# A change to a kernel

A Trainium2 kernel in Tile for eight cores. Each change is traced through the code before it is run; then its result is given, and at the end why.

## The inputs

From the reference program:

~~~python
D_MODEL = 1024
BATCH = 1
SEQ = 512
DEPTH = 1
LRU_WIDTH = D_MODEL // 2
LRU_BLOCKS = 8
LRU_BLOCK = LRU_WIDTH // LRU_BLOCKS
CONV_WIDTH = 4
LRU_C = 8.0
NSA_HEADS = 8
HEAD_DIM = 64
NSA_WIDTH = NSA_HEADS * HEAD_DIM
NSA_KV_HEADS = 2
NSA_GROUP = NSA_HEADS // NSA_KV_HEADS
KV_WIDTH = NSA_KV_HEADS * HEAD_DIM
N_BRANCH = 3
CMP_STRIDE = 16
CMP_BLOCK = 2 * CMP_STRIDE
CMP_HIDDEN = 256
SEL_BLOCK = 64
SEL_TOPK = 16
WINDOW = 512
Q_BLOCK = 128
SEL_Q_CHUNK = 16
MIX_WIDTH = LRU_WIDTH + NSA_WIDTH
IN_SPLITS = (LRU_WIDTH, LRU_WIDTH, NSA_WIDTH, KV_WIDTH, KV_WIDTH, KV_WIDTH, KV_WIDTH, KV_WIDTH, KV_WIDTH, N_BRANCH * NSA_HEADS, NSA_WIDTH)
IN_WIDTH = sum(IN_SPLITS)
ATTN_SCALE = HEAD_DIM ** -0.5
NEG_INF = -1e30
FORCE = 1e6
EPS = 1e-6
kernel_name = 'hymba_rglru_nsa_alibi_adaln_block'
~~~

The reference program's inputs, by name, type and shape, before any split over the cores:

~~~text
x: bfloat16 [1, 512, 1024]
c: bfloat16 [1, 1024]
w_ada: bfloat16 [1, 1024, 3072]
b_ada: bfloat16 [1, 3072]
norm_g: bfloat16 [1, 1024]
w_in: bfloat16 [1, 1024, 2840]
conv_w: bfloat16 [1, 4, 512]
conv_b: bfloat16 [1, 512]
w_rg_a: bfloat16 [1, 8, 64, 64]
b_rg_a: bfloat16 [1, 512]
w_rg_x: bfloat16 [1, 8, 64, 64]
b_rg_x: bfloat16 [1, 512]
lru_lambda: bfloat16 [1, 512]
cmp_pos_k: bfloat16 [1, 32, 64]
cmp_w1_k: bfloat16 [1, 2048, 256]
cmp_w2_k: bfloat16 [1, 256, 64]
cmp_pos_v: bfloat16 [1, 32, 64]
cmp_w1_v: bfloat16 [1, 2048, 256]
cmp_w2_v: bfloat16 [1, 256, 64]
g_q: bfloat16 [1, 64]
g_k_cmp: bfloat16 [1, 64]
g_k_slc: bfloat16 [1, 64]
g_k_win: bfloat16 [1, 64]
g_out_lru: bfloat16 [1, 512]
g_out_nsa: bfloat16 [1, 512]
w_out: bfloat16 [1, 1024, 1024]
~~~

## The kernel

This version passes the check below. Parts that the changes do not touch are left out, as marked.

~~~python
# ... lines 1 to 5 stand in the diff
F32 = mybir.dt.float32
FR = mybir.dt.float32r
OP = mybir.AluOpType
AF = mybir.ActivationFunctionType
# ... lines 10 to 15 stand in the diff
        "b_ada": (None, ALL),
        "conv_w": (None, None, ALL),
        "conv_b": (None, ALL),
        "w_rg_a": (None, ALL, None, None),
        "b_rg_a": (None, ALL),
        "w_rg_x": (None, ALL, None, None),
        "b_rg_x": (None, ALL),
        "lru_lambda": (None, ALL),
        "cmp_w1_k": (None, None, ("core_b", "hbm")),
        "cmp_w1_v": (None, None, ("core_b", "hbm")),
        "g_out_lru": (None, ALL),
        "g_out_nsa": (None, ALL),
    }
def kernel(tc, ins, outs):
    nc = tc.nc
    out = outs[0]
    V, S, G, PE = nc.vector, nc.scalar, nc.gpsimd, nc.tensor
    def act(o, i, f, bias=None, scale=None, accum=None):
        kw = {}
        if bias is not None:
            kw["bias"] = bias
        if scale is not None:
            kw["scale"] = scale
        if accum is not None:
            kw["accum_out"] = accum
        return S.activation(out=o, in_=i, func=f, **kw)
    def ts(o, i, s1, s2, op0, op1=None):
        if op1 is None:
            return V.tensor_scalar(out=o, in0=i, scalar1=s1, scalar2=None, op0=op0)
        return V.tensor_scalar(out=o, in0=i, scalar1=s1, scalar2=s2, op0=op0, op1=op1)
    def tt(o, a, b, op):
        return V.tensor_tensor(out=o, in0=a, in1=b, op=op)
    def stt(o, a, s, b, op0, op1):
        return V.scalar_tensor_tensor(out=o, in0=a, scalar=s, in1=b, op0=op0, op1=op1)
    def mm(o, l, r, start, stop, skip=False):
        if skip:
            return PE.matmul(out=o, lhsT=l, rhs=r, start=start, stop=stop, skip_group_check=True)
        return PE.matmul(out=o, lhsT=l, rhs=r, start=start, stop=stop)
    with (
        tc.sbuf_pool(name="sb", bufs=1) as sb,
        tc.sbuf_pool(name="wk", bufs=3) as wk,
        tc.psum_pool(name="pt", bufs=2) as pt,
        tc.psum_pool(name="pm", bufs=6) as pm,
    ):
        ALLENG = {mybir.EngineType.SP, mybir.EngineType.Pool, mybir.EngineType.PE, mybir.EngineType.Activation, mybir.EngineType.DVE}
# ... lines 61 to 64 left out
        gnr = sb.tile([128, 64], BF, name="gnr")
# ... lines 66 to 70 left out
        w_vz = sb.tile([128, 8, 216], BF, name="w_vz")
# ... lines 72 to 74 left out
        wol = sb.tile([128, 4, 1024], BF, name="wol")
        won = sb.tile([128, 4, 1024], BF, name="won")
        wg = sb.tile([128, 2, 128], BF, name="wg")
        xr = sb.tile([128, 512], BF, name="xr")
# ... lines 79 to 82 left out
        idf = sb.tile([128, 128], F32, name="idf")
        def tpose(o, i, n):
            PE.transpose(o, i, idn[0:n, 0:n])
        def tposef(o, i, n):
            PE.transpose(o, i, idf[0:n, 0:n])
        cau = sb.tile([128, 128], BF, name="cau")
        cmk = sb.tile([128, 4, 31], BF, name="cmk")
        val = sb.tile([128, 4], F32, name="val")
        slp = sb.tile([128, 8], F32, name="slp")
        slc = sb.tile([128, 1], F32, name="slc")
        ones = sb.tile([128, 128], BF, name="ones")
        zer = sb.tile([128, 64], BF, name="zer")
        qkT = sb.tile([65, 3, 512], FR, name="qkT")
        kcT = sb.tile([65, 32], FR, name="kcT")
# ... lines 97 to 99 left out
        epst = sb.tile([128, 1], F32, name="epst")
# ... lines 101 to 105 left out
        modf = mod[:].rearrange("p a b -> p (a b)")
        hT = sb.tile([128, 8, 512], BF, name="hT")
# ... lines 108 to 111 left out
        VN = ["conv_b", "b_rg_a", "b_rg_x", "lru_lambda", "g_q", "g_k_slc", "g_k_win", "g_k_cmp", "g_out_lru"]
        def vload(eng, nm):
            n = 4 + VN.index(nm)
            eng.dma_start(out=vecs[n:n + 1], in_=ins[nm][0].unsqueeze(0).unsqueeze(0).to_broadcast([1, 2, 64]))
        def sumsq(eng, i, lo, hi, o):
            junk = wk.tile([128, 1024], BF, name="junk")
            if eng is S:
                act(junk[:, lo:hi], xt[:, i, lo:hi], AF.Square, accum=o)
            else:
                V.scalar_tensor_tensor(out=junk[:, lo:hi], in0=xt[:, i, lo:hi], scalar=1.0, in1=xt[:, i, lo:hi], op0=OP.mult, op1=OP.mult, accum_out=o)
        def rstd(i, n):
            act(rsx[:, i:i + n], ssx[:, i:i + n], AF.Ln, bias=epst[:], scale=1.0 / 1024)
            act(rsx[:, i:i + n], rsx[:, i:i + n], AF.Exp, scale=-0.5)
        def xdiag(i):
            ts(dgx[:, i, :], idn[:], rsx[:, i:i + 1], None, OP.mult)
# ... lines 127 to 131 left out
        S.preload_act_table_set("natural_log_exp_and_others")
        S.dma_start(out=rows[0:8, :], in_=ins["norm_g"][0].rearrange("(r p) -> r p", p=128))
        S.dma_start(out=rows[8:11, :], in_=ins["b_ada"][0].rearrange("(r p) -> r p", p=128))
# ... lines 135 to 147 left out
        G.memset(idn[:], 0.0)
        G.affine_select(out=idn[:], in_=idn[:], compare_op=OP.not_equal, fill=1.0, base=0, pattern=[[-1, 128]], channel_multiplier=1)
        for h in range(8):
            G.memset(slp[:, h:h + 1], 2.0 ** (-(h + 1)))
        G.memset(epst[:], EPS)
        G.memset(al[0:64, 0:1], 0.0)
        G.iota(al[64:65, :], pattern=[[1, 512]], base=-256, channel_multiplier=0, allow_small_or_imprecise_dtypes=True)
        G.iota(alc[64:65, :], pattern=[[16, 31]], base=31 - 256, channel_multiplier=0, allow_small_or_imprecise_dtypes=True)
        G.dma_start(out=vecs[0:4], in_=ins["conv_w"][0].unsqueeze(1).to_broadcast([4, 2, 64]))
        for nm in VN[:7]:
            vload(G, nm)
        G.memset(wg[:], 0.0)
        ts(c1[:], cT[:], -1.0, 80.0, OP.mult, OP.min)
        act(c1[:], c1[:], AF.Exp)
        ts(c1[:], c1[:], 1.0, None, OP.add)
        V.reciprocal(out=c1[:], in_=c1[:])
        tt(c1[:], c1[:], cT[:], OP.mult)
        V.tensor_copy(out=sc[:, :, 0], in_=c1[:])
        tt(sc[:, :, 1], c1[:], sc[:, :, 0], OP.subtract)
        V.tensor_copy(out=idf[:], in_=idn[:])
        V.tensor_copy(out=slc[:], in_=slp[:, bass.ds(pdv, 1)])
        for b in (0, 1):
            ts(qkT[64:65, b, :], al[64:65, :], slc[64:65, :], None, OP.mult)
        ts(kcT[:, 31:32], al[0:65, 0:1], 0.0, None, OP.mult)
        ts(kcT[64:65, 0:31], alc[64:65, :], slc[64:65, :], None, OP.mult)
        with tc.collective(replica_groups=GROUPS, shared_outs=[mod[:]], sems=1) as cc:
            (rs,) = cc.sems
# ... lines 175 to 178 left out
            pmod = pt.tile([128, 512], F32, name="tp")
            for k in range(8):
                if k == 4:
                    ptr = pt.tile([128, 1024], BF, name="tp")
# ... lines 183 to 188 left out
            n = cc.remote_dma_broadcast_einops(mod[:], modm[:], remote_sem=rs, repeat="R p f -> S p R f")
            cc.wait_inc(rs, n, acquire=[mod[:]])
        px = [pm.tile([128, 512], F32, name="mm") for _ in range(6)] + [pt.tile([128, 512], F32, name="tp") for _ in range(2)]
        sumsq(S, 0, 0, 1024, ssx[:, 0:1])
        sumsq(V, 1, 0, 1024, ssx[:, 1:2])
        V.tensor_copy(out=w_l[0:1, 0, 0, 0:1], in_=ssx[0:1, 1:2])
# ... lines 195 to 223 left out
        G.dma_start(out=posr[0:16, :], in_=ins["cmp_pos_k"][0].rearrange("(a b) d -> a (b d)", b=2))
        G.dma_start(out=posr[16:32, :], in_=ins["cmp_pos_v"][0].rearrange("(a b) d -> a (b d)", b=2))
        G.dma_start(out=gnr[:], in_=ins["g_out_nsa"][0].unsqueeze(0).to_broadcast([128, 64]))
        G.tensor_scalar(out=qkT[64:65, 2, :], in0=al[64:65, :], scalar1=0.0, scalar2=1.0, op0=OP.mult, op1=OP.add)
        G.memset(val[:], 1.0)
        G.affine_select(out=val[:], in_=val[:], compare_op=OP.is_ge, fill=0.0, base=-31, pattern=[[128, 4]], channel_multiplier=1)
        G.memset(cmk[:], 0.0)
        G.affine_select(out=cmk[:], in_=cmk[:], compare_op=OP.is_ge, fill=NEG, base=-31, pattern=[[128, 4], [-16, 31]], channel_multiplier=1)
# ... lines 232 to 242 left out
        col = {nm: vc_[:, 4 + n:5 + n] for n, nm in enumerate(VN)}
        gqk = sb.tile([64, 3], F32, name="gqk")
        sp8 = sb.tile([128, 1], F32, name="sp8")
        spa = sb.tile([128, 2], F32, name="spa")
        def small_vecs():
            ptv = pt.tile([128, 1024], BF, name="tp")
# ... lines 249 to 259 left out
            ptv = pt.tile([128, 1024], BF, name="tp")
            tpose(ptv[:, 0:32], posr[:], 32)
            V.tensor_copy(out=posc[:], in_=ptv[:, 0:32])
        vv = sb.tile([128, 4, 2, 64], BF, name="vv")
        zz = sb.tile([128, 4, 88], F32, name="zz")
        pqs, rqs, qns, sqs = {}, {}, {}, {}
        def qk_mm(i):
            pqs[i] = pq = pm.tile([128, 512], F32, name="mm")
            for k in range(8):
                mm(pq[:, 0:192], hT[:, k, i * 128:(i + 1) * 128], w_qk[:, k, :], k == 0, k == 7)
        def pq3(i):
            return pqs[i][:, 0:192].rearrange("p (a b) -> p a b", b=64)
        def qk_sq(i):
            sqs[i] = sq = sb.tile([128, 3, 64], F32, name=f"sq{i}")
            act(sq[:], pq3(i), AF.Square)
        def qk_red(i):
            rqs[i] = rq = sb.tile([128, 3], F32, name=f"rq{i}")
            V.tensor_reduce(out=rq[:], in_=sqs[i][:], axis=AX.X, op=OP.add)
# ... lines 278 to 281 left out
        def qk_n(i):
            qns[i] = qn = sb.tile([128, 3, 64], F32, name=f"qn{i}")
            tt(qn[:], pq3(i), rqs[i][:].unsqueeze(2).to_broadcast([128, 3, 64]), OP.mult)
        def qk_t(i):
            pqt = pt.tile([128, 512], F32, name="tp")
# ... lines 287 to 292 left out
            pv = pm.tile([128, 512], F32, name="mm")
# ... lines 294 to 297 left out
        keo = sb.tile([128, 2, 256], BF, name="keo")
        pks = [pm.tile([128, 512], F32, name="mm") for _ in range(2)]
        plx = pm.tile([128, 512], F32, name="mm")
# ... lines 301 to 310 left out
        sg = sb.tile([128, 2, 256], F32, name="sg")
        la = sb.tile([128, 256], F32, name="la")
        av = sb.tile([128, 256], F32, name="av")
        om = sb.tile([128, 256], F32, name="om")
        ix = sb.tile([128, 256], F32, name="ix")
        hs = sb.tile([128, 256], F32, name="hs")
        hl = sb.tile([128, 1], F32, name="hl")
        zc = sb.tile([128, 256], F32, name="zc")
        zs = sb.tile([128, 256], F32, name="zs")
        sqh = sb.tile([128, 4, 2, 64], BF, name="sqh")
        ssl = sb.tile([128, 8], F32, name="ssl")
        yl = sb.tile([64, 8, 64], BF, name="yl")
        yla = sb.tile([128, 4, 64], BF, name="yla")
        sla = sb.tile([128, 8], F32, name="sla")
        box = {}
        def conv(j):
            stt(xc[:] if j < 3 else xcb[:], plx[:, j:j + 256], vc_[:, j:j + 1], xc[:], OP.mult, OP.add)
        def lru_gates_mm():
            box["g"] = pg = pm.tile([128, 2, 256], F32, name="mm")
            for t in range(2):
                mm(pg[:, t, :], wg[:, t, :], xcb[:], True, True)
# ... lines 332 to 338 left out
        def lru_z_mm():
            box["z"] = pz = pm.tile([128, 512], F32, name="mm")
# ... lines 341 to 349 left out
        def lru_ss():
            pss = [pm.tile([128, 512], F32, name="mm") for _ in range(2)]
            for hh in range(2):
                hp = hh * 64
                for s in range(4):
                    mm(pss[hh][:, s:s + 1], sqh[hp:hp + 64, s].rearrange("p a b -> p (a b)"), ones[hp:hp + 64, 0:1], True, True, True)
            for hh in range(2):
                V.tensor_copy(out=ssl[:, hh * 4:hh * 4 + 4], in_=pss[hh][:, 0:4])
# ... lines 358 to 361 left out
        hidE = sb.tile([128, 8, 31], BF, name="hidE")
        def mlp_mm():
            pb = pm.tile([128, 512], F32, name="mm")
# ... lines 365 to 367 left out
            ph = pm.tile([128, 512], F32, name="mm")
            for j in range(16):
                for kv, w1 in ((0, w1k), (1, w1v)):
                    mm(ph[kv * 64:kv * 64 + 64, 0:31], w1[:, j, :], keo[:, kv, j:j + 241:8], j == 0, j == 15)
            V.tensor_copy(out=hb[:], in_=pb[:, 0:1])
            ts(z[:], ph[:, 0:31], hb[:], None, OP.add)
        def gelu_a():
            tt(ga[:], z[:], z[:], OP.mult)
            ts(ga[:], ga[:], 0.044715, 1.0, OP.mult, OP.add)
            stt(ga[:], ga[:], -1.5957691216057308, z[:], OP.mult, OP.mult)
            ts(ga[:], ga[:], 80.0, None, OP.min)
            act(ga[:], ga[:], AF.Exp)
        def gelu_b():
            ts(ga[:], ga[:], 1.0, None, OP.add)
            V.reciprocal(out=ga[:], in_=ga[:])
            tt(hid[:], ga[:], z[:], OP.mult)
        sz = sb.tile([128, 4, 88], F32, name="sz")
        gl = sb.tile([128, 4, 3], F32, name="gl")
        zn = sb.tile([128, 4, 64], F32, name="zn")
        def sig3(o, i):
            act(o, i, AF.Exp, scale=-1.0)
            act(o, o, AF.Ln, bias=1.0)
            act(o, o, AF.Exp, scale=-1.0)
        su4 = sb.tile([128, 4, 2], F32, name="su4")
        cf4 = sb.tile([128, 4, 2], F32, name="cf4")
        o4 = sb.tile([128, 4, 64], F32, name="o4")
        yb4 = sb.tile([128, 4, 64], BF, name="yb4")
        ssn4 = sb.tile([128, 4], F32, name="ssn4")
        yn = sb.tile([64, 8, 64], BF, name="yn")
        yna = sb.tile([128, 4, 64], BF, name="yna")
        ssn = sb.tile([128, 8], F32, name="ssn")
        sna = sb.tile([128, 8], F32, name="sna")
        pss_, nms, pes, pts, pTs, pavs = {}, {}, {}, {}, {}, {}
        def a_s(i, b):
            nk = (i + 1) * 128
            pss_[i, b] = ps = pm.tile([128, 512], F32, name="mm")
            mm(ps[:, 0:nk], qkT[:, 2, i * 128:(i + 1) * 128], qkT[:, b, 0:nk], True, False, True)
            mm(ps[:, nk - 128:nk], idn[:], cau[:], False, True, True)
        def a_max(i, b):
            nk = (i + 1) * 128
            nms[i, b] = nm = sb.tile([128, 1], F32, name=f"nm{i}{b}")
            V.tensor_reduce(out=nm[:], in_=pss_[i, b][:, 0:nk], axis=AX.X, op=OP.max, negate=True)
        def a_exp(i, b):
            nk = (i + 1) * 128
            pes[i, b] = pe = sb.tile([128, 512], BF, name=f"pe{i}{b}")
            act(pe[:, 0:nk], pss_[i, b][:, 0:nk], AF.Exp, bias=nms[i, b][:], accum=su4[:, i, b:b + 1])
        def a_t(i, b):
            pts[i, b] = ptt = pt.tile([128, 1024], BF, name="tp")
            for j in range(i + 1):
                tpose(ptt[:, j * 128:(j + 1) * 128], pes[i, b][:, j * 128:(j + 1) * 128], 128)
        def a_cp(i, b, eng):
            nk = (i + 1) * 128
            pTs[i, b] = pT = sb.tile([128, 512], BF, name=f"pT{i}{b}")
            if eng is V:
                V.tensor_copy(out=pT[:, 0:nk], in_=pts[i, b][:, 0:nk])
            else:
                act(pT[:, 0:nk], pts[i, b][:, 0:nk], AF.Copy)
        def a_cf(i):
            V.reciprocal(out=cf4[:, i], in_=su4[:, i])
            tt(cf4[:, i], cf4[:, i], gl[:, i, 1:3], OP.mult)
        def a_av(i, b):
            if b == 0:
                pavs[i] = pm.tile([128, 512], F32, name="mm")
            for j in range(i + 1):
                mm(pavs[i][:, b * 64:(b + 1) * 64], pTs[i, b][:, j * 128:(j + 1) * 128], vv[:, j, b, :], b == 0 and j == 0, j == i, True)
        def a_o(i, first=None):
            if first is None:
                act(o4[:, i], pavs[i][:, 0:64], AF.Copy, scale=cf4[:, i, 0:1])
            else:
                stt(o4[:, i], pavs[i][:, 0:64], cf4[:, i, 0:1], first, OP.mult, OP.add)
            stt(o4[:, i], pavs[i][:, 64:128], cf4[:, i, 1:2], o4[:, i], OP.mult, OP.add)
        def a_sq(i):
            osq = sb.tile([128, 64], F32, name=f"osq{i}")
            act(osq[:], o4[:, i], AF.Square, accum=ssn4[:, i:i + 1])
        def a_y(i, n):
            tt(yb4[:, i:i + n], o4[:, i:i + n], zn[:, i:i + n], OP.mult)
        def a_yt(i, n, eng):
            pyt = pt.tile([128, 1024], BF, name="tp")
            for j in range(n):
                tpose(pyt[0:64, j * 128:(j + 1) * 128], yb4[:, i + j], 128)
            dst = yn[:, 2 * i:2 * i + 2 * n, :].rearrange("p a b -> p (a b)")
            if eng is V:
                V.tensor_copy(out=dst, in_=pyt[0:64, 0:128 * n])
            else:
                act(dst, pyt[0:64, 0:128 * n], AF.Copy)
        hsel = sb.tile([128, 4, 31], BF, name="hsel")
        vcm = sb.tile([31, 64], BF, name="vcm")
        ksq = sb.tile([31, 64], F32, name="ksq")
        kss = sb.tile([31, 1], F32, name="kss")
        kcn = sb.tile([31, 64], F32, name="kcn")
        cm = sb.tile([128, 4], F32, name="cm")
        ce = sb.tile([128, 4, 31], F32, name="ce")
        cp = sb.tile([128, 4, 31], BF, name="cp")
        cpT = sb.tile([31, 512], BF, name="cpT")
        oc = sb.tile([128, 4, 64], F32, name="oc")
        def c_kv():
            V.tensor_copy(out=hsel[:], in_=hidE[:, bass.ds((pdv // 4) * 4, 4), :])
            box["k"] = pkc = pm.tile([128, 512], F32, name="mm")
            for q in range(4):
                mm(pkc[0:31, 0:64], hsel[0:64, q, :], w2[0:64, q, :], q == 0, q == 3)
            box["v"] = pvc = pm.tile([128, 512], F32, name="mm")
            for q in range(4):
                mm(pvc[0:31, 0:64], hsel[64:128, q, :], w2[64:128, q, :], q == 0, q == 3)
            act(ksq[:], pkc[0:31, 0:64], AF.Square, accum=kss[:])
            act(kss[:], kss[:], AF.Ln, bias=epst[0:31], scale=1.0 / 64)
            act(kss[:], kss[:], AF.Exp, scale=-0.5)
        def c_kn():
            V.tensor_copy(out=vcm[:], in_=box["v"][0:31, 0:64])
            ts(kcn[:], box["k"][0:31, 0:64], kss[:], None, OP.mult)
        def c_kt():
            pct = pt.tile([128, 512], F32, name="tp")
            tposef(pct[0:64, 0:31], kcn[:], 31)
            ts(kcT[0:64, 0:31], pct[0:64, 0:31], gqk[:, 2:3], None, OP.mult)
        def c_s():
            psc = pm.tile([128, 512], F32, name="mm")
            box["s"] = pscv = psc[:, 0:128].rearrange("p (a b) -> p a b", a=4)
            for i in range(4):
                mm(pscv[:, i, :], qkT[:, 2, i * 128:(i + 1) * 128], kcT[:], True, False, True)
                mm(pscv[:, i, 0:31], idn[:], cmk[:, i, :], False, True, True)
        def c_max():
            V.tensor_reduce(out=cm[:], in_=box["s"][:, :, 0:31], axis=AX.X, op=OP.max)
            tt(ce[:], box["s"][:, :, 0:31], cm[:].unsqueeze(2).to_broadcast([128, 4, 31]), OP.subtract)
            act(cp[:], ce[:], AF.Exp)
        def c_t():
            box["t"] = pcp = pt.tile([128, 1024], BF, name="tp")
            for i in range(4):
                tpose(pcp[0:31, i * 128:(i + 1) * 128], cp[:, i, :], 128)
        def c_sum():
            V.tensor_reduce(out=cm[:], in_=cp[:], axis=AX.X, op=OP.add)
            V.reciprocal(out=cm[:], in_=cm[:])
            tt(cm[:], cm[:], val[:], OP.mult)
            tt(cm[:], cm[:], gl[:, :, 0], OP.mult)
        def c_cp():
            act(cpT[:], box["t"][0:31, 0:512], AF.Copy)
        def c_av():
            box["c"] = pcv = pm.tile([128, 512], F32, name="mm")
            for i in range(4):
                mm(pcv[:, i * 64:(i + 1) * 64], cpT[:, i * 128:(i + 1) * 128], vcm[:], i == 0, True, True)
        def c_oc():
            tt(oc[:], box["c"][:, 0:256].rearrange("p (a b) -> p a b", a=4), cm[:].unsqueeze(2).to_broadcast([128, 4, 64]), OP.mult)
        gb = sb.tile([128, 512], F32, name="gb")
        rl = sb.tile([128, 1], F32, name="rl")
# ... lines 510 to 517 stand in the diff
            for k in range(8):
                hp = (k // 4) * 64
                mm(pgb[hp:hp + 64, (k % 4) * 128:(k % 4) * 128 + 128], ones[:, 0:64], dgg[:, k, :], True, True, True)
            act(gb[:], pgb[:], AF.Copy)
        def rowrms(o, src):
            V.tensor_reduce(out=o, in_=src, axis=AX.X, op=OP.add)
            act(o, o, AF.Ln, bias=epst[:], scale=1.0 / 512)
            act(o, o, AF.Exp, scale=-0.5)
        def outproj(y, w):
            p = pm.tile([128, 512], F32, name="mm")
            for r in range(4):
                for hh in range(2):
                    mm(p[hh * 64:hh * 64 + 64, :], y[:, r, :], w[:, r, hh * 512:(hh + 1) * 512], r == 0, r == 3)
            return p
        box2 = {}
        def opencoll(outs_, k):
            box2["cm"] = cmgr = tc.collective(replica_groups=GROUPS, shared_outs=outs_, sems=k)
            box2["cc"] = cmgr.__enter__()
        def uncoll():
            box2["cm"].__exit__(None, None, None)
        for k in range(3):
            cmp_mm(k)
        mm(plx[0:64, 0:3], zer[:, 0:64], zer[:, 0:3], True, False, True)
        for k in range(3):
            lx_mm(k)
        for k in range(3, 8):
            cmp_mm(k)
            lx_mm(k)
        nc.sync.dma_start(out=w2[0:64], in_=ins["cmp_w2_k"][0].rearrange("(q p) c -> p q c", p=64))
        nc.sync.dma_start(out=w2[64:128], in_=ins["cmp_w2_v"][0].rearrange("(q p) c -> p q c", p=64))
        for hh in range(2):
            nc.sync.dma_start(out=xr[hh * 64:hh * 64 + 64, :], in_=ins["x"][0, bass.ds(psp * 64, 64), hh * 512:(hh + 1) * 512])
# ... lines 550 to 640 stand in the diff
        act(av[:], la[:], AF.Exp)
# ... lines 642 to 651 stand in the diff
        n = cc.remote_dma_broadcast_einops(hidE[:], hid[:], remote_sem=cc.sems[0], repeat="R p f -> S p R f")
# ... lines 653 to 832 stand in the diff
        a_y(0, 2)
        a_sq(0)
        a_sq(1)
        pyt01 = pt.tile([128, 1024], BF, name="tp")
        for j in range(2):
            tpose(pyt01[0:64, j * 128:(j + 1) * 128], yb4[:, 0 + j], 128)
        act(yn[:, 0:4, :].rearrange("p a b -> p (a b)"), pyt01[0:64, 0:256], AF.Copy)
        pss = pm.tile([128, 512], F32, name="mm")
        for h in range(2):
            mm(pss[:, h * 4:h * 4 + 4], sel[:, h].rearrange("p a b -> p (a b)"), ssn4[:], h == 0, True, True)
        V.tensor_copy(out=ssn[:].rearrange("p (i h) -> p h i", h=2), in_=pss[:, 0:8].rearrange("p (h i) -> p h i", h=2))
        cc = box2["cc"]
        n1 = cc.remote_dma_broadcast_einops(yna[:], yn[:], remote_sem=cc.sems[0], rearrange="R (p q) S f -> S (R p) q f", sizes={"q": 4})
        n2 = cc.remote_dma_broadcast_einops(sna[:].unsqueeze(2), ssn[:].unsqueeze(2), remote_sem=cc.sems[1], rearrange="R p S f -> S p R f")
# ... lines 847 to 861 stand in the diff
~~~

## The check

Each version is built for the chip and then run in the instruction-level simulator with its race detector on. The run must end, and the outputs must be finite and agree with the reference within bounds. A version can fail by a data race, a semaphore race, a deadlock, NaN or inf, wrong values, a read of memory that it has not written, or a refusal by the build. The simulator fills memory that was never written with NaN and refuses most reads of bytes that still belong to an earlier tile. Tile gives a tile its slot at its first write; tiles of one tag take their slots in the order in which the code first writes them, while other ready work may be reordered; a deadlock over slots is found when the kernel is built.

## Change 1, to the kernel above

~~~diff
--- before.py
+++ after.py
@@ -1,5 +1,6 @@
 from concourse import mybir
 import concourse.bass as bass
+from concourse.libnrt import PhysicalAddress, get_dma_mask_from_physical, logical_to_physical_core_id
 GROUPS = [list(range(8))]
 ALL = ("core_a", "core_b", "hbm")
 BF = mybir.dt.bfloat16
@@ -10,6 +11,9 @@
 AX = mybir.AxisListType
 NEG = -1e30
 EPS = 1e-6
+NQ = 1
+QW = 512 // NQ
+NE = 2
 def input_shard_spec():
     return {
         "w_ada": (None, None, ALL),
@@ -510,8 +514,8 @@
         rn = sb.tile([128, 1], F32, name="rn")
         base = sb.tile([128, 512], F32, name="base")
         f1 = sb.tile([128, 512], F32, name="f1")
-        res = sb.tile([128, 512], BF, name="res")
-        rall = sb.tile([128, 8, 512], BF, name="rall")
+        ress = [sb.tile([128, QW], BF, name=f"res{q}") for q in range(NQ)]
+        ralls = [sb.tile([128, 8, QW], BF, name=f"rall{q}") for q in range(NQ)]
         dgg = sb.tile([128, 8, 128], BF, name="dgg")
         def gate_rows():
             pgb = pm.tile([128, 512], F32, name="mm")
@@ -550,91 +554,91 @@
         nc.sync.dma_start(out=wol[:], in_=ins["w_out"][0, 0:512, :].rearrange("(p q) c -> p q c", q=4))
         ptv = pt.tile([128, 1024], BF, name="tp")
         tpose(ptv[:, 0:13], vecs[0:13].rearrange("a b c -> a (b c)"), 13)
+        act(keo[:, 1, :], pks[1][:, 0:256], AF.Copy)
+        opencoll([hidE[:]], 1)
+        qk_mm(2)
         act(keo[:, 0, :], pks[0][:, 0:256], AF.Copy)
-        opencoll([hidE[:]], 1)
-        qk_mm(0)
-        act(keo[:, 1, :], pks[1][:, 0:256], AF.Copy)
         V.tensor_copy(out=vc_[:, 0:13], in_=ptv[:, 0:13])
         stt(spa[:, 1:2], col["lru_lambda"], -1.0, col["lru_lambda"], OP.mult, OP.max)
         ts(spa[:, 0:1], col["lru_lambda"], -1.0, 0.0, OP.mult, OP.max)
         act(xc[:], plx[:, 0:256], AF.Identity, bias=col["conv_b"], scale=vc_[:, 0:1])
         ts(gqk[:], vc_[0:64, 9:12], col["g_q"][0:64], 0.125, OP.mult, OP.mult)
         qk_mm(1)
-        G.tensor_scalar(out=dgg[:, 2, :], in0=idf[:], scalar1=modf[:, 18:19], scalar2=None, op0=OP.mult)
+        G.tensor_scalar(out=dgg[:, 6, :], in0=idf[:], scalar1=modf[:, 22:23], scalar2=None, op0=OP.mult)
         act(spa[:, 1:2], spa[:, 1:2], AF.Exp, scale=-1.0)
         act(spa[:, 1:2], spa[:, 1:2], AF.Ln, bias=1.0)
         conv(1)
-        qk_sq(0)
-        G.tensor_scalar(out=dgg[:, 1, :], in0=idf[:], scalar1=modf[:, 17:18], scalar2=None, op0=OP.mult)
+        qk_sq(2)
+        G.tensor_scalar(out=dgg[:, 5, :], in0=idf[:], scalar1=modf[:, 21:22], scalar2=None, op0=OP.mult)
         ptp = pt.tile([128, 1024], BF, name="tp")
         tpose(ptp[:, 0:32], posr[:], 32)
         conv(2)
-        qk_mm(3)
+        qk_mm(0)
         qk_sq(1)
         V.tensor_copy(out=posc[:], in_=ptp[:, 0:32])
+        G.tensor_scalar(out=dgg[:, 7, :], in0=idf[:], scalar1=modf[:, 23:24], scalar2=None, op0=OP.mult)
+        conv(3)
+        qk_mm(3)
+        tt(sp8[:], spa[:, 0:1], spa[:, 1:2], OP.add)
+        qk_red(1)
+        G.tensor_scalar(out=dgg[:, 2, :], in0=idf[:], scalar1=modf[:, 18:19], scalar2=None, op0=OP.mult)
+        qk_sq(0)
+        ts(sp8[:], sp8[:], -8.0, None, OP.mult)
+        qk_red(2)
+        act(rqs[1][:], rqs[1][:], AF.Ln, bias=epst[:], scale=1.0 / 64)
+        lru_gates_mm()
+        G.tensor_scalar(out=dgg[:, 1, :], in0=idf[:], scalar1=modf[:, 17:18], scalar2=None, op0=OP.mult)
+        qk_red(0)
+        act(rqs[1][:], rqs[1][:], AF.Exp, scale=-0.5)
+        qk_sq(3)
+        pv2 = pm.tile([128, 512], F32, name="mm")
+        for k in range(8):
+            mm(pv2[:, 0:216], hT[:, k, 256:384], w_vz[:, k, :], k == 0, k == 7)
+        ts(sg[:, 0, :], box["g"][:, 0, :], col["b_rg_a"], -40.0, OP.add, OP.max)
+        act(rqs[0][:], rqs[0][:], AF.Ln, bias=epst[:], scale=1.0 / 64)
         G.tensor_scalar(out=dgg[:, 4, :], in0=idf[:], scalar1=modf[:, 20:21], scalar2=None, op0=OP.mult)
-        conv(3)
-        qk_mm(2)
-        tt(sp8[:], spa[:, 0:1], spa[:, 1:2], OP.add)
-        qk_red(0)
-        G.tensor_scalar(out=dgg[:, 5, :], in0=idf[:], scalar1=modf[:, 21:22], scalar2=None, op0=OP.mult)
-        qk_sq(3)
-        ts(sp8[:], sp8[:], -8.0, None, OP.mult)
-        qk_red(1)
-        act(rqs[0][:], rqs[0][:], AF.Ln, bias=epst[:], scale=1.0 / 64)
-        lru_gates_mm()
-        G.tensor_scalar(out=dgg[:, 3, :], in0=idf[:], scalar1=modf[:, 19:20], scalar2=None, op0=OP.mult)
+        act(rqs[2][:], rqs[2][:], AF.Ln, bias=epst[:], scale=1.0 / 64)
+        ts(sg[:, 1, :], box["g"][:, 1, :], col["b_rg_x"], -40.0, OP.add, OP.max)
+        act(rqs[0][:], rqs[0][:], AF.Exp, scale=-0.5)
+        act(rqs[2][:], rqs[2][:], AF.Exp, scale=-0.5)
+        G.tensor_scalar(out=dgg[:, 0, :], in0=idf[:], scalar1=modf[:, 16:17], scalar2=None, op0=OP.mult)
         qk_red(3)
-        act(rqs[0][:], rqs[0][:], AF.Exp, scale=-0.5)
-        qk_sq(2)
-        pv0 = pm.tile([128, 512], F32, name="mm")
-        for k in range(8):
-            mm(pv0[:, 0:216], hT[:, k, 0:128], w_vz[:, k, :], k == 0, k == 7)
-        act(rqs[1][:], rqs[1][:], AF.Ln, bias=epst[:], scale=1.0 / 64)
-        ts(sg[:, 0, :], box["g"][:, 0, :], col["b_rg_a"], -40.0, OP.add, OP.max)
-        G.tensor_scalar(out=dgg[:, 0, :], in0=idf[:], scalar1=modf[:, 16:17], scalar2=None, op0=OP.mult)
-        act(rqs[3][:], rqs[3][:], AF.Ln, bias=epst[:], scale=1.0 / 64)
-        ts(sg[:, 1, :], box["g"][:, 1, :], col["b_rg_x"], -40.0, OP.add, OP.max)
-        act(rqs[3][:], rqs[3][:], AF.Exp, scale=-0.5)
-        act(rqs[1][:], rqs[1][:], AF.Exp, scale=-0.5)
-        G.tensor_scalar(out=dgg[:, 7, :], in0=idf[:], scalar1=modf[:, 23:24], scalar2=None, op0=OP.mult)
-        qk_red(2)
         pb = pm.tile([128, 512], F32, name="mm")
         for j in range(16):
             mm(pb[0:64, 0:1], w1k[:, j, :], posc[:, j:j + 1], j == 0, j == 15)
             mm(pb[64:128, 0:1], w1v[:, j, :], posc[:, 16 + j:17 + j], j == 0, j == 15)
         act(sg[:], sg[:], AF.Exp, scale=-1.0)
-        qk_n(3)
-        G.tensor_scalar(out=dgg[:, 6, :], in0=idf[:], scalar1=modf[:, 22:23], scalar2=None, op0=OP.mult)
+        qk_n(1)
+        G.tensor_scalar(out=dgg[:, 3, :], in0=idf[:], scalar1=modf[:, 19:20], scalar2=None, op0=OP.mult)
         qk_n(0)
         ph = pm.tile([128, 512], F32, name="mm")
         for j in range(16):
             for kv, w1 in ((0, w1k), (1, w1v)):
                 mm(ph[kv * 64:kv * 64 + 64, 0:31], w1[:, j, :], keo[:, kv, j:j + 241:8], j == 0, j == 15)
         act(sg[:], sg[:], AF.Ln, bias=1.0)
-        qk_n(1)
+        qk_n(2)
         V.tensor_copy(out=hb[:], in_=pb[:, 0:1])
-        ts(zz[:, 0, :], pv0[:, 128:216], -40.0, None, OP.max)
+        ts(zz[:, 2, :], pv2[:, 128:216], -40.0, None, OP.max)
         lru_z_mm()
         act(sg[:], sg[:], AF.Exp, scale=-1.0)
         ts(z[:], ph[:, 0:31], hb[:], None, OP.add)
         tt(ga[:], z[:], z[:], OP.mult)
         ts(ga[:], ga[:], 0.044715, 1.0, OP.mult, OP.add)
-        act(rqs[2][:], rqs[2][:], AF.Ln, bias=epst[:], scale=1.0 / 64)
+        act(rqs[3][:], rqs[3][:], AF.Ln, bias=epst[:], scale=1.0 / 64)
         stt(ga[:], ga[:], -1.5957691216057308, z[:], OP.mult, OP.mult)
         G.tensor_tensor(out=ix[:], in0=sg[:, 1, :], in1=xcb[:], op=OP.mult)
         ts(ga[:], ga[:], 80.0, None, OP.min)
-        act(rqs[2][:], rqs[2][:], AF.Exp, scale=-0.5)
+        act(rqs[3][:], rqs[3][:], AF.Exp, scale=-0.5)
         ts(la[:], sg[:, 0, :], sp8[:], -1e-7, OP.mult, OP.min)
-        pqt0 = pt.tile([128, 512], F32, name="tp")
+        pqt2 = pt.tile([128, 512], F32, name="tp")
         for b in (2, 0, 1):
-            tposef(pqt0[0:64, b * 128:(b + 1) * 128], qns[0][:, b, :], 128)
-        act(vv[:, 0], pv0[:, 0:128].rearrange("p (a b) -> p a b", b=64), AF.Copy)
+            tposef(pqt2[0:64, b * 128:(b + 1) * 128], qns[2][:, b, :], 128)
+        act(vv[:, 2], pv2[:, 0:128].rearrange("p (a b) -> p a b", b=64), AF.Copy)
         act(ga[:], ga[:], AF.Exp)
         lru_z_ts()
-        pqt3 = pt.tile([128, 512], F32, name="tp")
+        pqt1 = pt.tile([128, 512], F32, name="tp")
         for b in (2, 0, 1):
-            tposef(pqt3[0:64, b * 128:(b + 1) * 128], qns[3][:, b, :], 128)
+            tposef(pqt1[0:64, b * 128:(b + 1) * 128], qns[1][:, b, :], 128)
         act(om[:], la[:], AF.Exp, scale=2.0)
         ts(ga[:], ga[:], 1.0, None, OP.add)
         V.reciprocal(out=ga[:], in_=ga[:])
@@ -642,10 +646,10 @@
         pv3 = pm.tile([128, 512], F32, name="mm")
         for k in range(8):
             mm(pv3[:, 0:216], hT[:, k, 384:512], w_vz[:, k, :], k == 0, k == 7)
-        qk_n(2)
+        qk_n(3)
         act(om[:], om[:], AF.Ln, bias=1.0, scale=-1.0)
         tt(hid[:], ga[:], z[:], OP.mult)
-        tt(qkT[0:64, 0:2, 384:512], pqt3[0:64, 0:256].rearrange("p (a b) -> p a b", a=2),
+        tt(qkT[0:64, 0:2, 128:256], pqt1[0:64, 0:256].rearrange("p (a b) -> p a b", a=2),
            gqk[:, 0:2].unsqueeze(2).to_broadcast([64, 2, 128]), OP.mult)
         act(zs[:], zc[:], AF.Exp, scale=-1.0)
         cc = box2["cc"]
@@ -653,180 +657,182 @@
         cc.wait_inc(cc.sems[0], n, acquire=[hidE[:]])
         uncoll()
         act(om[:], om[:], AF.Exp, scale=0.5)
-        tt(qkT[0:64, 0:2, 0:128], pqt0[0:64, 0:256].rearrange("p (a b) -> p a b", a=2),
+        tt(qkT[0:64, 0:2, 256:384], pqt2[0:64, 0:256].rearrange("p (a b) -> p a b", a=2),
            gqk[:, 0:2].unsqueeze(2).to_broadcast([64, 2, 128]), OP.mult)
         opencoll([yla[:], sla[:]], 2)
-        pv2 = pm.tile([128, 512], F32, name="mm")
+        pv0 = pm.tile([128, 512], F32, name="mm")
         for k in range(8):
-            mm(pv2[:, 0:216], hT[:, k, 256:384], w_vz[:, k, :], k == 0, k == 7)
+            mm(pv0[:, 0:216], hT[:, k, 0:128], w_vz[:, k, :], k == 0, k == 7)
         act(zs[:], zs[:], AF.Ln, bias=1.0)
         ts(zz[:, 3, :], pv3[:, 128:216], -40.0, None, OP.max)
+        act(qkT[0:64, 2, 256:384], pqt2[0:64, 256:384], AF.Copy)
+        act(zs[:], zs[:], AF.Exp, scale=-1.0)
+        pqt3 = pt.tile([128, 512], F32, name="tp")
+        for b in (2, 0, 1):
+            tposef(pqt3[0:64, b * 128:(b + 1) * 128], qns[3][:, b, :], 128)
+        G.tensor_tensor(out=ix[:], in0=ix[:], in1=om[:], op=OP.mult)
+        act(qkT[0:64, 2, 128:256], pqt1[0:64, 256:384], AF.Copy)
+        ts(zz[:, 0, :], pv0[:, 128:216], -40.0, None, OP.max)
+        act(vv[:, 0], pv0[:, 0:128].rearrange("p (a b) -> p a b", b=64), AF.Copy)
+        stt(zc[:], zc[:], col["g_out_lru"], zs[:], OP.mult, OP.mult)
+        pqt0 = pt.tile([128, 512], F32, name="tp")
+        for b in (2, 0, 1):
+            tposef(pqt0[0:64, b * 128:(b + 1) * 128], qns[0][:, b, :], 128)
+        act(vv[:, 3], pv3[:, 0:128].rearrange("p (a b) -> p a b", b=64), AF.Copy)
         act(qkT[0:64, 2, 384:512], pqt3[0:64, 256:384], AF.Copy)
-        act(zs[:], zs[:], AF.Exp, scale=-1.0)
-        pqt2 = pt.tile([128, 512], F32, name="tp")
-        for b in (2, 0, 1):
-            tposef(pqt2[0:64, b * 128:(b + 1) * 128], qns[2][:, b, :], 128)
-        G.tensor_tensor(out=ix[:], in0=ix[:], in1=om[:], op=OP.mult)
-        act(qkT[0:64, 2, 0:128], pqt0[0:64, 256:384], AF.Copy)
-        ts(zz[:, 2, :], pv2[:, 128:216], -40.0, None, OP.max)
-        act(vv[:, 2], pv2[:, 0:128].rearrange("p (a b) -> p a b", b=64), AF.Copy)
-        stt(zc[:], zc[:], col["g_out_lru"], zs[:], OP.mult, OP.mult)
-        pqt1 = pt.tile([128, 512], F32, name="tp")
-        for b in (2, 0, 1):
-            tposef(pqt1[0:64, b * 128:(b + 1) * 128], qns[1][:, b, :], 128)
-        act(vv[:, 3], pv3[:, 0:128].rearrange("p (a b) -> p a b", b=64), AF.Copy)
-        act(qkT[0:64, 2, 256:384], pqt2[0:64, 256:384], AF.Copy)
-        tt(qkT[0:64, 0:2, 256:384], pqt2[0:64, 0:256].rearrange("p (a b) -> p a b", a=2),
+        tt(qkT[0:64, 0:2, 384:512], pqt3[0:64, 0:256].rearrange("p (a b) -> p a b", a=2),
            gqk[:, 0:2].unsqueeze(2).to_broadcast([64, 2, 128]), OP.mult)
         pv1 = pm.tile([128, 512], F32, name="mm")
         for k in range(8):
             mm(pv1[:, 0:216], hT[:, k, 128:256], w_vz[:, k, :], k == 0, k == 7)
-        act(qkT[0:64, 2, 128:256], pqt1[0:64, 256:384], AF.Copy)
+        act(qkT[0:64, 2, 0:128], pqt0[0:64, 256:384], AF.Copy)
         V.tensor_tensor_scan(out=hs[0:64], data0=av[0:64], data1=ix[0:64], initial=0.0, op0=OP.mult, op1=OP.add)
         V.tensor_copy(out=hsel[:], in_=hidE[:, bass.ds((pdv // 4) * 4, 4), :])
-        a_s(0, 1)
+        pgb = pm.tile([128, 512], F32, name="mm")
+        for k in range(8):
+            hp = (k // 4) * 64
+            mm(pgb[hp:hp + 64, (k % 4) * 128:(k % 4) * 128 + 128], ones[:, 0:64], dgg[:, k, :], True, True, True)
         V.tensor_copy(out=hl[64:128], in_=hs[0:64, 255:256])
         V.tensor_tensor_scan(out=hs[64:128], data0=av[64:128], data1=ix[64:128], initial=hl[64:128], op0=OP.mult, op1=OP.add)
         act(vv[:, 1], pv1[:, 0:128].rearrange("p (a b) -> p a b", b=64), AF.Copy)
         pkc = pm.tile([128, 512], F32, name="mm")
         for q in range(4):
             mm(pkc[0:31, 0:64], hsel[0:64, q, :], w2[0:64, q, :], q == 0, q == 3)
-        a_s(0, 0)
-        act(ksq[:], pkc[0:31, 0:64], AF.Square, accum=kss[:])
+        tt(qkT[0:64, 0:2, 0:128], pqt0[0:64, 0:256].rearrange("p (a b) -> p a b", a=2),
+           gqk[:, 0:2].unsqueeze(2).to_broadcast([64, 2, 128]), OP.mult)
         pvc = pm.tile([128, 512], F32, name="mm")
         for q in range(4):
             mm(pvc[0:31, 0:64], hsel[64:128, q, :], w2[64:128, q, :], q == 0, q == 3)
-        tt(qkT[0:64, 0:2, 128:256], pqt1[0:64, 0:256].rearrange("p (a b) -> p a b", a=2),
-           gqk[:, 0:2].unsqueeze(2).to_broadcast([64, 2, 128]), OP.mult)
-        pgb = pm.tile([128, 512], F32, name="mm")
-        for k in range(8):
-            hp = (k // 4) * 64
-            mm(pgb[hp:hp + 64, (k % 4) * 128:(k % 4) * 128 + 128], ones[:, 0:64], dgg[:, k, :], True, True, True)
-        act(kss[:], kss[:], AF.Ln, bias=epst[0:31], scale=1.0 / 64)
+        act(sqh[:], hs[:].rearrange("p (a b) -> p a b", a=4).unsqueeze(2).to_broadcast([128, 4, 2, 64]), AF.Square)
         G.tensor_tensor(out=yl[:, 4:8, :].rearrange("p a b -> p (a b)"), in0=hs[64:128, :], in1=zc[64:128, :], op=OP.mult)
-        act(sqh[:], hs[:].rearrange("p (a b) -> p a b", a=4).unsqueeze(2).to_broadcast([128, 4, 2, 64]), AF.Square)
         V.tensor_tensor(out=yl[:, 0:4, :].rearrange("p a b -> p (a b)"), in0=hs[0:64, :], in1=zc[0:64, :], op=OP.mult)
+        a_s(3, 1)
         ts(zz[:, 1, :], pv1[:, 128:216], -40.0, None, OP.max)
-        act(kss[:], kss[:], AF.Exp, scale=-0.5)
-        a_max(0, 1)
-        a_s(3, 1)
-        a_max(0, 0)
-        act(sz[:], zz[:], AF.Exp, scale=-1.0)
-        ts(kcn[:], pkc[0:31, 0:64], kss[:], None, OP.mult)
+        act(ksq[:], pkc[0:31, 0:64], AF.Square, accum=kss[:])
         V.tensor_copy(out=vcm[:], in_=pvc[0:31, 0:64])
-        a_exp(0, 1)
+        act(gb[:], pgb[:], AF.Copy)
         V.tensor_copy(out=won[0:1, 0, 0:1], in_=hsel[0:1, 0, 0:1])
         nc.sync.dma_start(out=won[:], in_=ins["w_out"][0, 512:1024, :].rearrange("(p q) c -> p q c", q=4))
-        pct = pt.tile([128, 512], F32, name="tp")
-        tposef(pct[0:64, 0:31], kcn[:], 31)
+        a_s(3, 0)
         a_max(3, 1)
-        a_s(3, 0)
-        a_exp(0, 0)
-        act(sz[:], sz[:], AF.Ln, bias=1.0)
+        act(kss[:], kss[:], AF.Ln, bias=epst[0:31], scale=1.0 / 64)
+        act(sz[:], zz[:], AF.Exp, scale=-1.0)
+        pssl1 = pm.tile([128, 512], F32, name="mm")
+        for s in range(4):
+            mm(pssl1[:, s:s + 1], sqh[64:128, s].rearrange("p a b -> p (a b)"), ones[64:128, 0:1], True, True, True)
         pssl0 = pm.tile([128, 512], F32, name="mm")
         for s in range(4):
             mm(pssl0[:, s:s + 1], sqh[0:64, s].rearrange("p a b -> p (a b)"), ones[0:64, 0:1], True, True, True)
-        ts(kcT[0:64, 0:31], pct[0:64, 0:31], gqk[:, 2:3], None, OP.mult)
-        pssl1 = pm.tile([128, 512], F32, name="mm")
-        for s in range(4):
-            mm(pssl1[:, s:s + 1], sqh[64:128, s].rearrange("p a b -> p (a b)"), ones[64:128, 0:1], True, True, True)
         a_max(3, 0)
+        act(kss[:], kss[:], AF.Exp, scale=-0.5)
+        a_s(2, 1)
         a_exp(3, 1)
-        c_s()
+        ts(kcn[:], pkc[0:31, 0:64], kss[:], None, OP.mult)
+        V.tensor_copy(out=ssl[:, 0:4], in_=pssl0[:, 0:4])
         V.tensor_copy(out=ssl[:, 4:8], in_=pssl1[:, 0:4])
-        V.tensor_copy(out=ssl[:, 0:4], in_=pssl0[:, 0:4])
-        act(sz[:], sz[:], AF.Exp, scale=-1.0)
-        V.reciprocal(out=cf4[:, 0], in_=su4[:, 0])
+        a_exp(3, 0)
+        a_s(2, 0)
+        a_max(2, 1)
         cc = box2["cc"]
         n1 = cc.remote_dma_broadcast_einops(yla[:], yl[:], remote_sem=cc.sems[0], rearrange="R (p q) S f -> S (R p) q f", sizes={"q": 4})
         n2 = cc.remote_dma_broadcast_einops(sla[:].unsqueeze(2), ssl[:].unsqueeze(2), remote_sem=cc.sems[1], rearrange="R p S f -> S p R f")
         cc.wait_inc(cc.sems[0], n1, acquire=[yla[:]])
         cc.wait_inc(cc.sems[1], n2, acquire=[sla[:]])
         uncoll()
-        a_s(2, 1)
-        a_exp(3, 0)
-        V.tensor_reduce(out=cm[:], in_=box["s"][:, :, 0:31], axis=AX.X, op=OP.max)
-        G.tensor_tensor(out=zn[:], in0=zz[:, :, 0:64], in1=sz[:, :, 0:64], op=OP.mult)
-        a_s(2, 0)
-        tt(ce[:], box["s"][:, :, 0:31], cm[:].unsqueeze(2).to_broadcast([128, 4, 31]), OP.subtract)
-        a_max(2, 1)
-        act(gb[:], pgb[:], AF.Copy)
+        pct = pt.tile([128, 512], F32, name="tp")
+        tposef(pct[0:64, 0:31], kcn[:], 31)
         a_s(1, 1)
-        G.tensor_tensor(out=zn[:], in0=zn[:], in1=gnr[:].unsqueeze(1).to_broadcast([128, 4, 64]), op=OP.mult)
+        opencoll([yna[:], sna[:]], 2)
+        for t in ralls:
+            G.memset(t[:], 0.0)
         a_max(2, 0)
+        act(sz[:], sz[:], AF.Ln, bias=1.0)
         a_s(1, 0)
         a_exp(2, 1)
+        ts(kcT[0:64, 0:31], pct[0:64, 0:31], gqk[:, 2:3], None, OP.mult)
+        a_s(0, 1)
+        a_max(1, 1)
+        a_s(0, 0)
+        a_exp(2, 0)
+        a_max(1, 0)
         a_t(3, 1)
-        a_max(1, 1)
-        opencoll([yna[:], sna[:]], 2)
+        a_max(0, 1)
+        c_s()
+        a_max(0, 0)
+        a_exp(1, 1)
+        V.reciprocal(out=cf4[:, 3], in_=su4[:, 3])
+        V.reciprocal(out=cf4[:, 2], in_=su4[:, 2])
+        a_exp(1, 0)
+        a_t(3, 0)
+        V.tensor_reduce(out=cm[:], in_=box["s"][:, :, 0:31], axis=AX.X, op=OP.max)
+        a_exp(0, 1)
+        tt(ce[:], box["s"][:, :, 0:31], cm[:].unsqueeze(2).to_broadcast([128, 4, 31]), OP.subtract)
+        pl = outproj(yla, wol)
+        a_exp(0, 0)
+        a_cp(3, 0, V)
         act(cp[:], ce[:], AF.Exp)
-        a_t(3, 0)
-        a_max(1, 0)
-        a_exp(2, 0)
+        V.reciprocal(out=cf4[:, 1], in_=su4[:, 1])
+        a_cp(3, 1, S)
+        V.reciprocal(out=cf4[:, 0], in_=su4[:, 0])
+        V.tensor_reduce(out=rl[:], in_=sla[:], axis=AX.X, op=OP.add)
         V.tensor_reduce(out=cm[:], in_=cp[:], axis=AX.X, op=OP.add)
+        V.reciprocal(out=cm[:], in_=cm[:])
+        act(sz[:], sz[:], AF.Exp, scale=-1.0)
+        tt(cm[:], cm[:], val[:], OP.mult)
+        act(rl[:], rl[:], AF.Ln, bias=epst[:], scale=1.0 / 512)
         V.tensor_copy(out=gl[:], in_=sz[:, :, 64:88].rearrange("p i (a b) -> p i a b", b=8)[:, :, :, bass.ds(pdv, 1)].rearrange("p i a o -> p i (a o)"))
-        a_cp(3, 0, V)
-        a_exp(1, 1)
-        V.reciprocal(out=cm[:], in_=cm[:])
+        G.tensor_tensor(out=zn[:], in0=zz[:, :, 0:64], in1=sz[:, :, 0:64], op=OP.mult)
+        act(rl[:], rl[:], AF.Exp, scale=-0.5)
+        c_t()
+        tt(cf4[:, 1], cf4[:, 1], gl[:, 1, 1:3], OP.mult)
         tt(cf4[:, 0], cf4[:, 0], gl[:, 0, 1:3], OP.mult)
-        c_t()
-        tt(cm[:], cm[:], val[:], OP.mult)
-        a_exp(1, 0)
-        V.reciprocal(out=cf4[:, 3], in_=su4[:, 3])
         tt(cm[:], cm[:], gl[:, :, 0], OP.mult)
-        V.reciprocal(out=cf4[:, 2], in_=su4[:, 2])
+        tt(cf4[:, 2], cf4[:, 2], gl[:, 2, 1:3], OP.mult)
         tt(cf4[:, 3], cf4[:, 3], gl[:, 3, 1:3], OP.mult)
-        tt(cf4[:, 2], cf4[:, 2], gl[:, 2, 1:3], OP.mult)
-        pl = outproj(yla, wol)
-        V.tensor_reduce(out=rl[:], in_=sla[:], axis=AX.X, op=OP.add)
+        stt(base[:], pl[:], rl[:], gb[:], OP.mult, OP.mult)
+        a_t(2, 1)
         c_cp()
-        V.reciprocal(out=cf4[:, 1], in_=su4[:, 1])
-        tt(cf4[:, 1], cf4[:, 1], gl[:, 1, 1:3], OP.mult)
-        a_cp(3, 1, S)
-        act(rl[:], rl[:], AF.Ln, bias=epst[:], scale=1.0 / 512)
-        act(rl[:], rl[:], AF.Exp, scale=-0.5)
-        a_t(2, 1)
-        stt(base[:], pl[:], rl[:], gb[:], OP.mult, OP.mult)
-        a_t(1, 1)
-        c_av()
-        a_cp(2, 1, S)
+        G.tensor_tensor(out=zn[:], in0=zn[:], in1=gnr[:].unsqueeze(1).to_broadcast([128, 4, 64]), op=OP.mult)
         a_av(3, 0)
         a_av(3, 1)
+        tt(base[:], base[:], xr[:], OP.add)
+        a_cp(2, 1, S)
+        a_t(1, 1)
+        a_t(2, 0)
         a_cp(1, 1, S)
-        tt(base[:], base[:], xr[:], OP.add)
-        a_t(2, 0)
+        c_av()
+        a_cp(2, 0, V)
+        a_t(1, 0)
         c_oc()
-        a_t(1, 0)
-        stt(o4[:, 3], pavs[3][:, 0:64], cf4[:, 3, 0:1], oc[:, 3], OP.mult, OP.add)
-        a_cp(2, 0, V)
-        a_cp(1, 0, V)
         a_t(0, 1)
-        stt(o4[:, 3], pavs[3][:, 64:128], cf4[:, 3, 1:2], o4[:, 3], OP.mult, OP.add)
         a_av(2, 0)
         a_av(2, 1)
+        a_cp(1, 0, V)
         a_cp(0, 1, S)
-        a_y(3, 1)
-        a_sq(3)
+        stt(o4[:, 3], pavs[3][:, 0:64], cf4[:, 3, 0:1], oc[:, 3], OP.mult, OP.add)
         a_t(0, 0)
+        stt(o4[:, 3], pavs[3][:, 64:128], cf4[:, 3, 1:2], o4[:, 3], OP.mult, OP.add)
         a_av(1, 0)
         a_av(1, 1)
         stt(o4[:, 2], pavs[2][:, 0:64], cf4[:, 2, 0:1], oc[:, 2], OP.mult, OP.add)
         a_cp(0, 0, V)
-        pyt3 = pt.tile([128, 1024], BF, name="tp")
-        for j in range(1):
-            tpose(pyt3[0:64, j * 128:(j + 1) * 128], yb4[:, 3 + j], 128)
+        a_sq(3)
         stt(o4[:, 2], pavs[2][:, 64:128], cf4[:, 2, 1:2], o4[:, 2], OP.mult, OP.add)
         act(o4[:, 1], pavs[1][:, 0:64], AF.Copy, scale=cf4[:, 1, 0:1])
         a_av(0, 0)
         a_av(0, 1)
+        a_y(3, 1)
         a_y(2, 1)
         a_sq(2)
-        V.tensor_copy(out=yn[:, 6:8, :].rearrange("p a b -> p (a b)"), in_=pyt3[0:64, 0:128])
+        pyt3 = pt.tile([128, 1024], BF, name="tp")
+        for j in range(1):
+            tpose(pyt3[0:64, j * 128:(j + 1) * 128], yb4[:, 3 + j], 128)
+        stt(o4[:, 1], pavs[1][:, 64:128], cf4[:, 1, 1:2], o4[:, 1], OP.mult, OP.add)
+        act(o4[:, 0], pavs[0][:, 0:64], AF.Copy, scale=cf4[:, 0, 0:1])
         pyt2 = pt.tile([128, 1024], BF, name="tp")
         for j in range(1):
             tpose(pyt2[0:64, j * 128:(j + 1) * 128], yb4[:, 2 + j], 128)
-        stt(o4[:, 1], pavs[1][:, 64:128], cf4[:, 1, 1:2], o4[:, 1], OP.mult, OP.add)
-        act(o4[:, 0], pavs[0][:, 0:64], AF.Copy, scale=cf4[:, 0, 0:1])
+        V.tensor_copy(out=yn[:, 6:8, :].rearrange("p a b -> p (a b)"), in_=pyt3[0:64, 0:128])
         act(yn[:, 4:6, :].rearrange("p a b -> p (a b)"), pyt2[0:64, 0:128], AF.Copy)
         stt(o4[:, 0], pavs[0][:, 64:128], cf4[:, 0, 1:2], o4[:, 0], OP.mult, OP.add)
         tt(o4[:, 0:2], o4[:, 0:2], oc[:, 0:2], OP.add)
@@ -847,15 +853,27 @@
         cc.wait_inc(cc.sems[0], n1, acquire=[yna[:]])
         cc.wait_inc(cc.sems[1], n2, acquire=[sna[:]])
         uncoll()
-        with tc.collective(replica_groups=GROUPS, shared_outs=[rall[:]], sems=1) as cc:
-            (rs,) = cc.sems
+        with tc.collective(replica_groups=GROUPS, shared_outs=[t[:] for t in ralls], sems=NQ) as cc:
             pn = outproj(yna, won)
             rowrms(rn[:], sna[:])
-            stt(f1[:], pn[:], rn[:], gb[:], OP.mult, OP.mult)
-            tt(res[:], f1[:], base[:], OP.add)
-            n = cc.remote_dma_broadcast_einops(rall[:], res[:], remote_sem=rs, repeat="R p f -> S p R f")
-            cc.wait_inc(rs, n, acquire=[rall[:]])
-        ov = out[0].rearrange("(r t) (h n) -> h t r n", t=64, h=2)
-        nc.sync.dma_start(out=ov[0], in_=rall[0:64])
-        S.dma_start(out=ov[1], in_=rall[64:128])
+            for q in range(NQ):
+                cs = slice(q * QW, (q + 1) * QW)
+                stt(f1[:, cs], pn[:, cs], rn[:], gb[:, cs], OP.mult, OP.mult)
+                tt(ress[q][:], f1[:, cs], base[:, cs], OP.add)
+            for arm in tc.SwitchCoreId([mybir.EngineType.Pool]):
+                me = arm.logical % 8
+                root = logical_to_physical_core_id(arm.logical % 128 - me, arm.node_id_4, trn_type="TRN2")
+                pa = PhysicalAddress.from_phys(root)
+                mask = get_dma_mask_from_physical(arm.pa.phys, root)
+                eng = [e for e in range(16) if mask >> e & 1]
+                use = sum(1 << e for e in eng[:NE])
+                for q in range(NQ):
+                    cc.remote_dma(ralls[q][:, me, :], ress[q][:], remote_sem=cc.sems[q], pid=pa.pnc, routing_id=pa.rid, dma_engine_mask=use)
+                if me == 0:
+                    for q in range(NQ):
+                        cc.wait_inc(cc.sems[q], 8 * NE, acquire=[ralls[q][:]])
+        ov = out[0].rearrange("(r t) (h q n) -> q h t r n", t=64, h=2, q=NQ)
+        for q in range(NQ):
+            nc.sync.dma_start(out=ov[q, 0], in_=ralls[q][0:64])
+            S.dma_start(out=ov[q, 1], in_=ralls[q][64:128])
         manual.__exit__(None, None, None)
~~~

### Trace

1. Hunks in order.
- Imports: address helpers. Constants: `NQ = 1`, `QW = 512`, `NE = 2`.
- Tiles: `res` and `rall` become the lists `ress` and `ralls`, one entry each, [128,512] and [128,8,512] BF.
- First half of the body: qk order becomes 2, 1, 0, 3; `pv2` comes early and `pv0` late; the `dgg` writes are permuted; the transposes run pqt2, pqt1, pqt3, pqt0.
- Second half: `pgb` moves early, and scores run 3, 2, 1, 0; softmax, compressed branch and `a_av` are interleaved anew; `opencoll([yna[:], sna[:]], 2)` moves up; `G.memset(t[:], 0.0)` is added over `ralls`.
- Tail: the broadcast of `res` becomes per-core `remote_dma` to one root inside `tc.SwitchCoreId`, with a wait only for `me == 0`; the output view gains a `q` axis.

2. Space. `ress[0]` is 1 KiB per partition and `ralls[0]` is 8 KiB, the sizes of the tiles they replace. No growth.

3. Tag "mm", six slots, first half. Order: pks0, pks1, plx, pq2, pq1, pq0, pq3, g, pv2, pb, ph, z, pv3, pv0, pv1. pq3 needs one of the first three: both `keo` copies stand before it. g takes the other pks slot. pv2 takes plx, last read by `conv(3)`, which stands before. Can pb deadlock? Live are pq2, pq1, pq0, pq3, g, pv2. g is freed by the two `ts(sg...)` lines above pb. Even if pb had to take pq2's slot, `qk_n(2)` needs only `rqs[2]`, whose Exp stands above, and the Vector work ahead of it (`qk_n(1)`, `qk_n(0)`) does not read pb. No cycle. ph and z then find the pq slots freed by those `qk_n` lines. pv3 finds pb and ph freed by `hb` and `z`; `qk_n(3)` after it does not need pv3.

4. Tag "mm", second half: pgb, pkc, pvc, s31, s30, pssl1, pssl0, s21, s20, s11, s10, s01, s00, psc, pl, pav3, pcv, pav2, pav1, pav0, pss, pn. At s30, `act(gb[:], pgb[:], AF.Copy)` and the `vcm` copy have already been written. At pssl0 the live set is pkc, s31, s30, pssl1, pssl0: five. s21 is the sixth. Before s20 come `a_exp(3, 1)`, `kcn` and both `ssl` copies. At s01: s21, s20, s11, s10, s01 at most, with `a_exp(2, 1)` above. At psc: s11, s10, s01, s00, psc, since `a_exp(2, 0)` stands above. pl is the sixth; the remaining exps above and below it do not read pl. Before pav3, `base` has read pl. pav3, pcv, pav2, pav1, pav0 are five. It fits.

5. Tag "tp", two slots: ptv, ptp, pqt2, pqt1, pqt3, pqt0, pct, t31, t30, pcp, t21, t11, t20, t10, t01, t00, pyt3, pyt2, pyt01. pqt3 needs pqt2: its `tt` to 256:384 and its `act` both precede. pqt0 needs pqt1: the `tt` to 128:256 and the `act` precede. pct needs pqt3: both readers precede. t31 needs pqt0: both readers precede. t30 needs pct: the `kcT` line precedes. pcp needs t31 or t30: `a_cp(3, 0, V)` and `a_cp(3, 1, S)` both precede `c_t()`. t11 needs t21 or pcp: `c_cp()` and `a_cp(2, 1, S)` precede. t20 takes the other slot. t10 follows `a_cp(1, 1, S)` and `a_cp(2, 0, V)`. t00 follows `a_cp(1, 0, V)` and `a_cp(0, 1, S)`. pyt01 follows the copies out of pyt3 and pyt2. Every release precedes its need in code order.

6. Does any moved read come before its write? `a_s(3, 1)` reads `qkT` over all 512 keys: columns 128:256, 256:384, 384:512, and last 0:128 (`tt` just before `pvc`) are written above it. Query rows 2 for tile 3 come from `pqt3[0:64, 256:384]`, above. Row 64 was set earlier. `c_s()` reads all query columns and `kcT`, written above. `dgg` blocks 6, 5, 7, 2, 1, 4, 0, 3 make all eight before `pgb`.

7. Statistics. `qk_red(1)` follows `qk_sq(1)`, `qk_red(2)` follows `qk_sq(2)`, `qk_red(0)` follows `qk_sq(0)`, and `qk_red(3)` follows `qk_sq(3)`; each Ln/Exp pair follows its reduction and precedes its `qk_n`. `zz` slices 2, 3, 0, 1 are all written before `act(sz[:], zz[:], ...)`. `sz` runs Exp, Ln, Exp, then `gl` is copied, and only then are the four `cf4` products taken. `su4` pairs precede each reciprocal. `ce` reads the max in `cm` before `cm` is overwritten by the sum. `oc` is written by `c_oc()` before the `o4[:, 3]` line. No stale name was found.

8. Several matmuls with `start` in one PSUM bank: pgb writes two partition halves with separate `start`; the zero region, per the Trainium skill's PSUM page, is per bank and written quadrants, and every such matmul is a complete single product, so cleared bits lose nothing. pavs uses `start` only at b == 0, j == 0, with b = 0 issued first each time. That is sound: columns 64:128 find clear bits and overwrite.

9. The memset. `G.memset(t[:], 0.0)` writes 4096 BF elements per partition in SBUF, legal for GpSimd. Could it wipe a remote row? It stands before the last `tc.collective(..., shared_outs=[t[:] for t in ralls], sems=NQ)`, whose declared shared outputs tie peers' writes to this core's readiness after earlier accesses of those bytes. It also gives the seven non-root cores written bytes for the output DMA.

10. The gather by hand. Core me = 0 writes `ralls[0][:, 0, :]` on the root, me = 3 writes row 3, me = 7 row 7: disjoint. `root` is `logical_to_physical_core_id` of `arm.logical % 128 - me`, so the base of the group of eight. `use` has the lowest two engines of the permitted mask. The wait is `8 * NE` = 16. Does that equal all arrivals? A DMA's increment counts its participating engines' last descriptors, as the Trainium skill's DMA page explains; two engines per sender and eight senders give 16, so no proper subset reaches 16. The exact increment of `remote_dma` under a mask is not in the printed lines, but the constant agrees. If the mask held fewer than two engines the root would hang; the mask helper is not printed.

11. Semaphore use: one semaphore, one wait at the full total, no intermediate threshold. On cores 1 to 7 nothing increments and nothing waits, so no hang. The removed wait acquired `rall` on every core; now only the root has incoming writes, so only it needs one. Output DMAs on SP and ACT read `ralls` after the Pool arm; Tile orders them behind the acquire. `ress` is not rewritten after sending.

12. Values. `ov[q, 0]` for q = 0 is [64, 8, 512], matching `ralls[0][0:64]`. The root gets the same full result as before. The others store zeros; whether their outputs are compared is not shown. The memset makes zeros there explicit, consistent with an output taken from the root core.

13. Weighing: no slot cycle, no unwritten read and no legality fault follows from the printed lines. The riskiest new access is the root's read of `ralls` after two-engine sends, closed by `cc.wait_inc(cc.sems[q], 8 * NE, acquire=[ralls[q][:]])`. The residual risks are the engine mask's count and zeros on non-root outputs. The forecast is a pass.

Verdict before the run: it passes the check (chance of passing: 73 in 100).

### Result

The version passed the check.

## Why change 1 passed

A near version read memory that it had not written, or went out of bounds:

~~~text
concourse.bass_interp.WorkerFailure: Worker process crashed during simulation: 2 (exit code 1), 3 (exit code 1), 4 (exit code 1), 5 (exit code 1), 6 (exit code 1), 7 (exit code 1), 8 (exit code 1)
Worker 2 raised RuntimeError: Attempt to read data for sbuf tensor rall0_408 (id: 111) accessed memory that's uninitialized
(The other workers' errors are in this exception's `raised`, and on stderr.)
~~~

From that version to this one:

~~~diff
--- before.py
+++ after.py
@@ -744,4 +744,6 @@
         a_s(1, 1)
         opencoll([yna[:], sna[:]], 2)
+        for t in ralls:
+            G.memset(t[:], 0.0)
         a_max(2, 0)
         act(sz[:], sz[:], AF.Ln, bias=1.0)
~~~

The new gather writes only the root: each core calls `cc.remote_dma(ralls[q][:, me, :], ress[q][:], ...)` with the root's `pid` and `routing_id`. Yet every core runs `nc.sync.dma_start(out=ov[q, 0], in_=ralls[q][0:64])` and the matching `S.dma_start`. On the seven other cores no result row arrives, so the place most likely to break is that read.

The near version lacked only `for t in ralls:` / `G.memset(t[:], 0.0)`. Its message, `Attempt to read data for sbuf tensor rall0_408 ... uninitialized`, names the q = 0 tile, and workers 2 to 8 crashed, seven of eight; worker 1 is likely the root. The message does not name the reading instruction, but the printed code reads `ralls` only in the two output DMAs. The removed broadcast had written `rall` on every core, which protected the same reads there.

With the memset, all 4096 elements per partition are written before the read. The rule, from the stated check and the message: memory must be written before it is read. The memset stands before the collective that declares `shared_outs=[t[:] for t in ralls]`. On the root, the output DMAs wait through `acquire=[ralls[q][:]]` for 8 * 2 = 16, so all eight rows are in.

On a chip. No chip run of this version is shown, and a pass in the simulator leaves that open.

The trace in hindsight. The forecast was right, and step 9 decided it: the memset "gives the seven non-root cores written bytes". Step 4 is false: "pl is the sixth". `a_exp(1, 1)`, `a_exp(1, 0)`, `a_exp(0, 1)` and `ce` precede `outproj(yla, wol)`, so in code order only the s00 scores and pl are live, two of six. Step 11 is false: "nothing increments and nothing waits". The join pads the other arms' count up to the largest, 16, and the later output DMAs wait for it. Step 10 left the mask helper open and step 12 the comparison of outputs; in the simulator the pass settles that 16 is reached and the zeros are accepted. Step 9's ordering of peers' writes rested on unprinted collective behaviour.

To carry over. When a broadcast to every core becomes a gather to one root, check that each remaining core still writes the receive buffer before any unconditional read of it after the join.
